# A change to a kernel

A Trainium2 kernel in raw Bass. Each change is traced through the code before it is run; then its result is given, and at the end why.

## The inputs

From the reference program:

~~~python
D_MODEL = 1024
BATCH = 1
SEQ = 512
DEPTH = 2
N_HEADS = 16
HEAD_DIM = D_MODEL // N_HEADS
D_FF = -(-8 * D_MODEL // (3 * 256)) * 256
N_A_LAYERS = DEPTH // 2
N_B_LAYERS = DEPTH - N_A_LAYERS
BLOCK = 128
ROPE_THETA = 10000.0
NORM_EPS = 1e-6
DILATED_BRANCHES = ((128, 1), (512, 4), (2048, 16))
DEPTH_2 = 1
HG_HEADS = 4
HG_KDIM = 128
HG_VDIM = 128
HG_KWIDTH = HG_HEADS * HG_KDIM
HG_WIDTH = HG_HEADS * HG_VDIM
DA_HEADS = 4
DA_HEAD_DIM = 64
DA_WIDTH = DA_HEADS * 2 * DA_HEAD_DIM
MIX_WIDTH = HG_WIDTH + DA_WIDTH
IN_SIZES = (HG_KWIDTH, HG_KWIDTH, HG_WIDTH, HG_WIDTH, DA_WIDTH, DA_WIDTH, DA_WIDTH)
IN_WIDTH = sum(IN_SIZES)
D_FF_2 = -(-8 * D_MODEL // (3 * 256)) * 256
CHUNK = 64
Q_BLOCK = 128
EPS = 1e-6
N_MOD = 6
_drawn_inputs = setup_inputs
def setup_inputs(seed=0):
    out = dict(first_inputs(seed))
    for name, value in second_inputs(seed + 1).items():
        if name != "x":
            out[name + "_2"] = value
    return out
def setup_inputs(seed=0):
    import zlib
    import numpy as np
    out = dict(_drawn_inputs(seed))
    spreads = {}
    factors = {'norm_mix': 3.272,
     'norm_kv': 8.0,
     'norm_ffn': 2.922,
     'norm_final': 2.708,
     'b_ada_2': 4.443,
     'norm1_w_2': 7.539,
     'hgrn_gnorm_w_2': 8.0,
     'diff_lambda_k1_2': 4.634,
     'diff_lambda_q2_2': 64.0,
     'diff_lambda_k2_2': 64.0,
     'diff_subln_w_2': 64.0,
     'norm2_w_2': 8.0,
     'final_norm_w_2': 7.678}
    for name, (base, spread) in spreads.items():
        noise = np.random.default_rng([zlib.crc32(name.encode()), seed]).standard_normal(out[name].shape)
        drawn = base * np.exp(spread * noise) if base else spread * noise
        out[name] = __import__('jax').numpy.asarray(drawn.astype(out[name].dtype))
    for name, factor in factors.items():
        out[name] = (out[name] * factor).astype(out[name].dtype)
    return out
~~~

## The kernel

This version passes the check below. Parts that the changes do not touch are left out, as marked.

~~~python
from contextlib import ExitStack
import concourse.bass as bass
import numpy as np
from concourse import mybir
P = 128
S = 512
D = 1024
KT = D // P
NB = S // P
F = 2816
FT = F // P
PAIRS = 8
HG = 4
EPS = 1e-6
UNIT = KT * P
# ... lines 16 to 25 left out
LEVELS = (64, 32, 16, 8, 4, 2, 1)
# ... lines 27 to 40 left out
DUO = [(kind, 0) for kind in "fqigvd"]
# ... lines 42 to 44 left out
UNIT_OF = {name: n for n, name in enumerate(DUO)}
BANK_OF = {"f": 7, "q": 6, "i": 7, "g": 6, "v": 7, "d": 6, "k": 6}
SOURCE = {"q": ("recur", 0), "f": ("recur", 1), "i": ("recur", 2), "g": ("recur", 3),
          "v": ("diff", 0), "d": ("diff", 1), "k": ("diff", 2)}
class Since:
    def __init__(self, sem, base):
        self.sem, self.base = sem, base
def wait(eng, signal, value):
    if isinstance(value, int) and value <= 0:
        return
    if isinstance(signal, Since):
        eng.wait_ge(signal.sem, value + signal.base)
    else:
        eng.wait_ge(signal, value)
class Units:
    def __init__(self, weights, count, body, ring, before, used, widths=None):
        self.weights, self.count, self.body, self.ring = weights, count, body, ring
        self.first, self.used = before, list(used)
        self.widths = widths or [KT] * body
        self.last = False
        self.places = tuple(range(ring))
# ... lines 66 to 70 left out
    def number(self, t, j):
        return t * self.body + (self.first + j)
# ... lines 73 to 77 left out
def build(nc, a, out):
    ctx = ExitStack()
    with ctx:
# ... lines 81 to 89 left out
        def sem(name):
            return ctx.enter_context(nc.semaphore(name))
# ... lines 92 to 94 left out
        xh = place("xh", [P, KT, S], F32R)
        xl = place("xl", [P, KT, S], F32R)
        raw = place("raw", [P, 4, UNIT], F32)
# ... lines 98 to 102 left out
        ones = place("ones", [P, P], F32)
        sqsum = place("sqsum", [P, S], F32)
        rstd = place("rstd", [P, S], F32)
        var = place("var", [P, S], F32)
# ... lines 107 to 112 left out
        tmp = [tmps[:, n] for n in range(5)]
        ada_w = [wada[:, :], tmps[:, 0:2].rearrange("p a b -> p (a b)")]
        ada_part = [tmps[:, 2, 0:P], tmps[:, 2, P:2 * P]]
        sq = [tmp[3], tmp[4]]
# ... lines 117 to 127 left out
        scale1, scale2 = small[:, 18:26], small[:, 26:34]
        peak, negpeak, mass, share = (small[:, 34 + 8 * n:42 + 8 * n] for n in range(4))
        work = small[:, 66:96]
        bias_parts, bias = small[:, 34:38], small[:, 38:40]
# ... lines 132 to 180 left out
        hq, hk = put("hq", [P, S], F32), put("hk", [P, S], F32)
# ... lines 182 to 186 left out
        qd, kd = put("qd", [P, S], F32), put("kd", [P, S], F32)
# ... lines 188 to 190 left out
        oraw = put("oraw", [P, S], F32)
        twin = place("twin", [P, S], F32, where["hgate1"])
        amat = place("amat", [P, NB, P], F32, nc_wada)
        qch = wada[:, S:2 * S]
        restart, elog_d, cum, hv, droot, onew = sqsum, tmp[0], tmp[1], tmp[2], tmp[3], tmp[4]
        xin = layout(region)("xin", [P, NB, D], F32)
        ps = ctx.enter_context(nc.psum_tensor("ps", [P, 8, S], F32))
# ... lines 198 to 201 left out
        mm_done = sem("mm_done")
        phases = []
        before, used = 0, [0] * 4
        for name, count, body, ring in (("qkv", 8, 3, 3), ("o_a", 2, 4, 4), ("gu0", 11, 4, 4), ("down0", 4, 6, 3),
                                        ("qkvb", 8, 3, 3), ("o_b", 2, 4, 4), ("gu1", 11, 4, 4), ("down1", 4, 6, 3),
                                        ("duo", 1, len(DUO), 4), ("mix", 2, 4, 4),
                                        ("gu2", 11, 4, 4), ("down2", 4, 6, 3)):
# ... lines 209 to 288 left out
        def product(pe, u, t, j, bank, hi, lo, k0=0, start=True, stop=True, ready=None, midway=None, part=None,
                    late=None, read=None):
            pe.wait_ge(lo_done, u.number(t, j) + 1)
            s, n = u.slot(j), u.widths[j]
            for k in range(n) if part is None else part:
                w = slice(k * P, (k + 1) * P)
                if k == 5 and midway is not None:
                    midway()
                if k == n - 1 and late is not None:
                    late()
                if callable(ready):
                    ready(k0 + k)
                elif ready is not None:
                    wait(pe, ready, k0 + k + 1)
                pe.matmul(ps[:, bank], whi[:, s, w], hi[:, k0 + k], start=start and k == 0, stop=False)
                pe.matmul(ps[:, bank], whi[:, s, w], lo[:, k0 + k], start=False, stop=False)
                mm = pe.matmul(ps[:, bank], wlo[:, s, w], hi[:, k0 + k], start=False,
                               stop=stop and k == n - 1)
                if read is not None and k < n - 1:
                    mm.then_inc(read, 1)
            if k == n - 1:
                mm.then_inc(mm_done, 1)
# ... lines 311 to 314 left out
        def column(name, k, n=1):
            at = VEC[name][0]
            return vec[:, bass.ds(k + at, n)] if not isinstance(k, int) else vec[:, at + k:at + k + n]
# ... lines 318 to 327 left out
        f_late, f_early = sem("f_late"), sem("f_early")
        f_sum, f_rstd, f_root = Since(e_total, 3), Since(e_rstd, 10 + NB), Since(e_root, 4)
# ... lines 330 to 336 stand in the diff
                 self.squared,
                 self.added,
                 self.total,
# ... lines 340 to 350 stand in the diff
            hold(act, r.h_new, m + 1)
            if gain is None:
                return
            act.activation(xh[:, m], h[:, m], ACT.Copy, scale=column(gain, m)).then_inc(r.x_hi.sem, 1)
        def raw_hi(act, r, m, scale):
            act.activation(xh[:, m], h[:, m], ACT.Copy, scale=scale[:, bass.ds(m, 1)]).then_inc(r.x_hi.sem, 1)
        def raw_lo(dve, r, m, scale):
            wait(dve, r.x_hi, m + 1)
            dve.scalar_tensor_tensor(xl[:, m], h[:, m], scale[:, bass.ds(m, 1)], xh[:, m].bitcast(F32),
                                     ALU.mult, ALU.subtract).then_inc(r.x_lo.sem, 1)
        def shift_high(act, n):
            act.wait_ge(ada_out, (1, 4)[n])
            act.activation(shifts[n][:, :, 0], mod[:, 24 * n:24 * n + KT], ACT.Copy).then_inc(shift_hi, 1)
        def shift_low(dve, n):
            dve.wait_ge(shift_hi, n + 1)
            dve.tensor_tensor(shifts[n][:, :, 1], mod[:, 24 * n:24 * n + KT], shifts[n][:, :, 0].bitcast(F32),
                              ALU.subtract).then_inc(shift_lo, 1)
        def shift_products(pe, u, n, bank):
            pe.wait_ge(shift_lo, n + 1)
            for j in range(2):
                pe.wait_ge(lo_done, u.number(0, j) + 1)
                for k in range(KT):
                    w = slice(k * P, (k + 1) * P)
                    for part in (whi, wlo):
                        mm = pe.matmul(ps[:, bank, 2 * j:2 * j + 2], part[:, u.slot(j), w], shifts[n][:, k, :],
                                       start=k == 0 and part is whi, stop=k == KT - 1 and part is wlo, skip_group_check=True)
                mm.then_inc(biased, 1)
        def biases(dve, n, bank, sign):
            dve.wait_ge(biased, 2 * n + 2)
            dve.tensor_copy(bias_parts, ps[:, bank, 0:4]).then_inc(bias_step, 1)
            dve.wait_ge(bias_step, 3 * n + 1)
            dve.tensor_scalar(bias[:, 0:1], bias_parts[:, 0:1], bias_parts[:, 1:2], sign, ALU.add, ALU.mult)\
               .then_inc(bias_step, 1)
            dve.tensor_scalar(bias[:, 1:2], bias_parts[:, 2:3], bias_parts[:, 3:4], 1.0, ALU.add, ALU.mult)\
               .then_inc(bias_step, 1)
# ... lines 386 to 393 left out
        def pool_squares(pool, r, prior, ada=None, tiles=KT):
            def load_ada(start, stop):
                for n in range(24 * ada + start, 24 * ada + min(stop, 24)):
                    wait(pool, ada_sum, n - 1)
                    pool.dma_start(ada_w[n % 2], a["ada"][n, :, :]).then_inc(ada_in[n % 2], 16)
            if ada is not None:
                wait(pool, (f0, f1)[ada].lo, FT)
                load_ada(0, 2)
            if prior is not None:
                wait(pool, prior.total, 1)
            pool.memset(sqsum[:, :], 0.0).then_inc(r.added.sem, 1)
            for m in range(tiles):
                if ada is not None:
                    load_ada(3 * m + 2, 3 * m + 5)
                wait(pool, r.squared, m + 1)
                wait(pool, r.added, m + 1)
                pool.tensor_tensor(sqsum[:, :], sqsum[:, :], sq[m % 2][:, :], ALU.add).then_inc(r.added.sem, 1)
        def twin_squares_pool(pool):
# ... lines 412 to 417 left out
            for m in range(KT):
                load_ada(3 * m + 2, 3 * m + 5)
                if 1 <= m < KT - 1:
# ... lines 421 to 423 left out
                    for sums, latest in (plain, gained):
                        pool.tensor_tensor(sums, sums, latest, ALU.add).then_inc(twin_added, 1)
        def total(pe, r, bank):
            wait(pe, r.added, KT + 1)
            pe.matmul(ps[:, bank], ones[:, :], sqsum[:, :], start=True, stop=True).then_inc(r.total.sem, 1)
        def root(act, r):
            wait(act, r.rstd, 1)
            act.activation(tmp[3][:, :], var[:, :], ACT.Ln).then_inc(r.root.sem, 1)
            wait(act, r.root, 1)
            act.activation(tmp[4][:, :], tmp[3][:, :], ACT.Exp, scale=-0.5).then_inc(r.root.sem, 1)
        def refine(dve, r, bank, dst=None):
            refine_var(dve, r, bank)
            refine_rest(dve, r, dst)
# ... lines 437 to 452 stand in the diff
        v_tok = sem("v_tok")
        z_done = sem("z_done")
# ... lines 455 to 466 left out
        class FeedForward:
            sems = [sem(f"ff_{n}") for n in ("gate", "up", "silu", "prod", "hi", "lo")]
            def __init__(self, before):
                (self.gate,
                 self.up,
                 self.silu,
                 self.prod,
                 self.hi, self.lo) = (Since(s, before * FT) for s in FeedForward.sems)
        f0, f1, f2 = FeedForward(0), FeedForward(1), FeedForward(2)
        class Softmax:
            def __init__(self, tag, rotary):
# ... lines 478 to 500 left out
        class HeadNorm:
            def __init__(self):
                self.copied = sem("hn_copied")
                self.squared = sem("hn_squared")
                self.total = sem("hn_total")
                self.steps = sem("hn_steps")
                self.root = sem("hn_root")
                self.gained = sem("hn_gained")
                self.scaled = sem("hn_scaled")
                self.hi, self.lo = sem("hn_hi"), sem("hn_lo")
# ... lines 511 to 514 left out
        ada_sum = sem("ada_sum")
        ada_done = sem("ada_done")
        ada_out = sem("ada_out")
        set_v, set_a = sem("set_v"), sem("set_a")
        y_hi, y_lo = sem("y_hi"), sem("y_lo")
        shift_hi, shift_lo = sem("shift_hi"), sem("shift_lo")
        biased, bias_step = sem("biased"), sem("bias_step")
        raw_scaled, raw_read = sem("raw_scaled"), sem("raw_read")
        read_before = {"1": 0, "2": KT - 1}
        twin_squared, twin_added = sem("twin_squared"), sem("twin_added")
        twin_total, twin_var, twin_root = Since(e_total, 1), Since(e_rstd, 5 + NB), Since(e_root, 2)
        n_scaled = {r: sem(f"n{r}_scaled") for r in ("x", "1", "2")}
        n_hi = {r: sem(f"n{r}_hi") for r in ("1", "2")}
        n_lo = {r: sem(f"n{r}_lo") for r in ("1", "2")}
        duo_out = sem("duo_out")
        tables_in, masks_in, alibi_in = sem("tables_in"), sem("masks_in"), [sem(f"alibi_in{i}") for i in range(2)]
        cleared = sem("cleared")
        turned, token = sem("turned"), sem("token")
        class Recurrence:
            def __init__(self):
                self.gate = sem("rc_gate")
                self.inverse = sem("rc_inverse")
                self.log = sem("rc_log")
                self.scan = sem("rc_scan")
                self.diff = sem("rc_diff")
                self.exp = sem("rc_exp")
                self.lev = sem("rc_lev")
                self.kch, self.qch = sem("rc_kch"), sem("rc_qch")
                self.level = sem("rc_level")
                self.pick = sem("rc_pick")
                self.cross = sem("rc_cross")
                self.crossed = sem("rc_crossed")
        class Difference:
            def __init__(self):
                self.scored = sem("df_scored")
                self.masked = sem("df_masked")
                self.peaked = sem("df_peaked")
                self.exped = sem("df_exped")
                self.shared = sem("df_shared")
                self.scaled = sem("df_scaled")
                self.mixed = sem("df_mixed")
                self.flipped = sem("df_flipped")
                self.flat = sem("df_flat")
# ... lines 558 to 574 left out
        def res_act(act, u, r, gain, rooted=True, begun=0, ada=None, raw=None, extra=None):
            per = 1 if u.body == 4 else 3
            def body(t, end=False):
                for j in range(u.body):
                    if not leading(t) or j >= begun:
                        split_hi(act, u, ahead(u, t, j, end))
                    if extra is not None and end and j == u.body - 1:
                        extra()
                    if ada is not None:
                        ada_scale(act, ada, t, j)
# ... lines 585 to 592 stand in the diff
                with act.Fori(1, u.count - 1) as t:
                    body(t)
# ... lines 595 to 600 stand in the diff
            def body(t, end=False):
                for j in range(u.body):
                    if not leading(t) or j >= begun:
                        split_lo(dve, u, ahead(u, t, j, end))
                    if extra is not None and end and j == u.body - 1:
                        extra()
                    final = end and j == u.body - 1
                    if ada is not None and not final:
                        ada_product(dve, ada, t, j)
                    if j % per == per - 1:
# ... lines 611 to 618 stand in the diff
                            dve.tensor_tensor(h[:, m], ps[:, bank], h[:, m], ALU.add).then_inc(r.h_new.sem, 1)
# ... lines 620 to 625 stand in the diff
                    if raw is not None and j % per == per - 1:
                        raw_lo(dve, r, m, raw)
            body(0)
# ... lines 629 to 634 left out
        def early_pe(pe, u, hi, lo, vacated):
            for j in range(2):
                if j:
                    vacated()
                product(pe, u, 0, j, EARLY[j], hi, lo, stop=False, part=range(KT - 1))
        def res_pe(pe, u, r, hi, lo, ready, ada=None, sum_now=True, twin=False, early=0, banks=EARLY):
            per = 1 if u.body == 4 else 3
            def body(t, end=False):
                for j in range(u.body):
# ... lines 644 to 659 left out
                    product(pe, u, t, j, j // per, hi, lo, k0, start=j % per == 0, stop=j % per == per - 1,
                            ready=ready if first else None)
# ... lines 662 to 674 left out
        def twin_totals(pe):
            pe.wait_ge(twin_squared, 2 * KT - 1)
            pe.matmul(ps[:, 7], ones[:, :], plain[1], start=False, stop=True).then_inc(twin_total.sem, 1)
            pe.wait_ge(twin_squared, 2 * KT)
            pe.matmul(ps[:, 6], ones[:, :], gained[1], start=False, stop=True).then_inc(twin_total.sem, 1)
        def ffn_act(act, u, f, raw=False):
# ... lines 681 to 700 left out
        def ffn_dve(dve, u, f, scaled=True, raw=False):
            def body(t):
                for j in range(4):
# ... lines 704 to 706 left out
                    if j % 2:
# ... lines 708 to 720 left out
                        if early:
                            dve.scalar_tensor_tensor(tmp[2 + i][:, :], tmp[2 + i][:, :], bias[:, 1:2], tmp[i][:, :],
                                                     ALU.add, ALU.mult).then_inc(f.prod.sem, 1)
# ... lines 724 to 732 left out
        def ffn_pe(pe, u, f, ready, behind_first=None):
            def body(t):
                for j in range(4):
                    wait(pe, f.up, 2 * t + (j // 2 - 1))
                    first = isinstance(t, int) and j == 0
                    product(pe, u, t, j, j, xh, xl, ready=ready if first else None)
                    if first and behind_first is not None:
                        total(pe, behind_first, 7)
# ... lines 741 to 743 left out
        def raw_ffn_pe(pe, u, f, r, key):
            def body(t):
# ... lines 746 to 756 stand in the diff
                body(t)
        def ada_scale(act, half, t, j):
            par = j % 2
            act.wait_ge(ada_in[par], t * 48 + 16 * ((24 * half + j) // 2 + 1))
            for k in range(KT):
                w = ada_w[par][:, k * P:(k + 1) * P]
                last = act.activation(w, w, ACT.Copy, scale=csil[:, k:k + 1])
            last.then_inc(ada_scaled, 1)
        def ada_product(dve, half, t, j):
# ... lines 766 to 768 left out
            dve.tensor_tensor(w[:, 0:4 * P], w[:, 0:4 * P], w[:, 4 * P:8 * P], ALU.add).then_inc(ada_half, 1)
            dve.wait_ge(ada_half, t * 12 + (2 * (24 * half + j) + 1))
            dve.tensor_tensor(w[:, 0:2 * P], w[:, 0:2 * P], w[:, 2 * P:4 * P], ALU.add).then_inc(ada_half, 1)
            dve.wait_ge(ada_half, t * 12 + (2 * (24 * half + j) + 2))
            wait(dve, ada_done, n - 1)
            dve.tensor_tensor(ada_part[par], w[:, 0:P], w[:, P:2 * P], ALU.add).then_inc(ada_sum, 1)
# ... lines 775 to 833 left out
        def twin_dve(dve, r):
# ... lines 835 to 838 left out
            dve.scalar_tensor_tensor(twin[:, :], ps[:, 6], 1.0 / D, var[:, :], ALU.mult, ALU.add).then_inc(twin_var.sem, 1)
# ... lines 840 to 842 left out
            dve.tensor_tensor(twin[:, :], twin[:, :], tmp[4][:, :], ALU.mult).then_inc(twin_var.sem, 1)
            wait(dve, twin_var, 3)
            dve.scalar_tensor_tensor(twin[:, :], twin[:, :], -0.5, tmp[4][:, :], ALU.mult, ALU.mult).then_inc(twin_var.sem, 1)
            wait(dve, twin_var, 4)
            dve.scalar_tensor_tensor(twin[:, :], twin[:, :], 1.5, tmp[4][:, :], ALU.add, ALU.mult).then_inc(twin_var.sem, 1)
        def modulate_dve(dve, key, scale, shift, factor, tmp):
            for m in range(KT):
                if m >= 2:
                    dve.wait_ge(n_lo[key], m - 1)
                    dve.wait_ge(n_hi[key], m - 1)
                dve.scalar_tensor_tensor(tmp[m % 2][:, :], h[:, m], scale[:, m:m + 1], factor[:, :],
                                         ALU.mult, ALU.mult).then_inc(n_scaled[key], 1)
                if m:
                    lower_dve(dve, key, shift, m - 1, tmp)
            lower_dve(dve, key, shift, KT - 1, tmp)
        def lower_dve(dve, key, shift, m, tmp):
# ... lines 859 to 868 stand in the diff
                else:
                    act.wait_ge(mm_done, u.number(0, 1) + 1)
                act.activation(xh[:, m], tmp[m % 2][:, :], ACT.Identity,
                               bias=mod[:, shift + m:shift + m + 1]).then_inc(n_hi[key], 1)
        def soft_pe(pe, u, s, vt, q, k, vtk, pr, prt):
            def a_(t):
# ... lines 875 to 887 left out
                mm.then_inc(s.turned, 1)
# ... lines 889 to 908 left out
        def soft_act(act, s, vtk, pr):
            def a_(t):
                for i in range(2):
# ... lines 912 to 917 left out
                    for b in range(NB):
                        w = (NB - b) * P
                        at = 4 * i + b
                        act.activation(pr[i][:, OFF[b]:OFF[b] + w], pr[i][:, OFF[b]:OFF[b] + w], ACT.Exp,
                                       bias=negpeak[:, at:at + 1], accum_out=mass[:, at:at + 1])\
# ... lines 923 to 975 left out
        def _(pool):
# ... lines 977 to 996 left out
            for t in range(HG):
                pool.wait_ge(duo_out, UNIT_OF["q", t] + 1)
                pool.wait_ge(rc.exp, 9 * t + 1)
                wait(pool, rc.cross, t)
                pool.tensor_tensor(qch, hq[:, :], elog_d, ALU.mult).then_inc(rc.qch, 1)
                for kind in "vd":
                    split_lo(pool, u, ahead(u, 0, UNIT_OF[kind, t], False), in_turn=True)
                if 1 <= t < HG - 1:
# ... lines 1005 to 1011 stand in the diff
            gains = VEC["mix0"][1]
            act.dma_start(vec[:, 0:gains], a["vectors"][:, 0:gains]).then_inc(const_in, 16)
# ... lines 1014 to 1027 left out
            def entry_copy(m):
                act.wait_ge(e_lo, m + 1)
                act.activation(h[:, m], ps[:, entry_bank(m)], ACT.Copy).then_inc(e_copied, 1)
            for m in range(KT):
                act.wait_ge(in_t, m + 1)
                act.activation(xh[:, m], ps[:, entry_bank(m)], ACT.Copy, scale=column("mix0", m)).then_inc(e_hi, 1)
# ... lines 1034 to 1104 left out
            def output_hi(s, t):
                flat_act(act, s, probt, t)
                hold(act, s.pv, t + 1)
                act.activation(oh[:, t], ps[:, 0 if closing(t) else 7], ACT.Copy).then_inc(s.hi, 1)
# ... lines 1109 to 1117 left out
            shift_high(act, 0)
            act.wait_ge(ada_out, 3)
            twin_squares_act(act, U["down1"], r1f, scale1)
# ... lines 1121 to 1123 left out
            def gate_out():
                act.wait_ge(raw_scaled, 1)
                act.wait_ge(bias_step, 3)
                act.activation(cum, kd[:, :], ACT.Exp, scale=-1.0, bias=bias[:, 0:1]).then_inc(duo_out, 1)
# ... lines 1128 to 1134 stand in the diff
                act.wait_ge(mm_done, u.number(0, UNIT_OF[kind, t]) + 1)
                act.activation(dst, ps[:, BANK_OF[kind]], function, **more).then_inc(duo_out, 1)
            def head_square(m, bank):
                act.wait_ge(valued, m + 1)
                wait(act, hn.lo, m)
                act.activation(onew, ps[:, bank], ACT.Square).then_inc(hn.squared, 1)
                act.activation(oraw[:, :], ps[:, bank], ACT.Copy).then_inc(hn.copied, 1)
            def head_root(m):
                act.wait_ge(hn.steps, 4 * m + 1)
                act.activation(droot, var[:, :], ACT.Ln).then_inc(hn.root, 1)
                act.wait_ge(hn.root, 2 * m + 1)
                act.activation(droot, droot, ACT.Exp, scale=-0.5).then_inc(hn.root, 1)
            def head_hi(m, tile):
                act.wait_ge(hn.scaled, m + 1)
                act.activation(oh[:, tile], onew, ACT.Copy).then_inc(hn.hi, 1)
            def token_out(m, bank, dst):
                act.wait_ge(turned, m + 1)
                wait(act, valued, m - 1)
                act.activation(dst[:, :, :].rearrange("p a b -> p (a b)"), ps[:, bank], ACT.Copy).then_inc(token, 1)
# ... lines 1154 to 1166 left out
            def decays(t, n):
# ... lines 1168 to 1172 left out
                key, query = halves(levels[:, n], LEVELS[n - 1])
                act.activation(key, key, ACT.Exp, scale=-1.0)
                act.activation(query, query, ACT.Exp).then_inc(rc.exp, 1)
# ... lines 1176 to 1182 left out
            for t in range(-1, HG):
                n = t + 1
                more = n < HG
                if t >= 1:
                    head_root(2 * t - 1)
                if t >= 0 and more:
                    high("f", n)
                if t >= 0:
                    act.wait_ge(rc.cross, t + 1)
                    act.activation(crossb[:, 0:4, :].rearrange("p a b -> p (a b)"), ps[:, 4], ACT.Copy)
                    act.activation(crossb[:, 4:6, :].rearrange("p a b -> p (a b)"), ps[:, 5, 0:2 * P], ACT.Copy)\
                       .then_inc(rc.crossed, 1)
                if more:
# ... lines 1196 to 1207 stand in the diff
                    head_hi(2 * t - 1, HG + t - 1)
                if t >= 0:
                    wait(act, df.scored, 8 * t)
# ... lines 1211 to 1216 stand in the diff
                    act.wait_ge(rc.scan, n + 1)
# ... lines 1218 to 1223 stand in the diff
                    wait(act, rc.qch, n)
                    wait(act, rc.lev, 7 * n)
                    wait(act, rc.level, 8 * n)
                    if n:
                        unit_out("q", n, ACT.Copy, hq[:, :])
                    else:
                        query_out()
                    decays(n, 0)
# ... lines 1232 to 1251 stand in the diff
                    token_out(2 * n, 4, vtok2)
                if t >= 0:
                    act.wait_ge(df.flipped, t + 1)
                    act.activation(dprob[1][:, :], tri_ps[0], ACT.Copy).then_inc(df.flat, 1)
                if more:
# ... lines 1257 to 1259 left out
                if more:
                    decays(n, 4)
                    decays(n, 5)
                    high("v", n)
                    act.wait_ge(turned, 2 * n + 1)
# ... lines 1265 to 1307 left out
        def _(dve):
# ... lines 1309 to 1458 left out
            wait(dve, r1a.rstd, 4)
            ffn_dve(dve, U["gu1"], f1)
            dve.wait_ge(ada_out, 1)
            dve.scalar_tensor_tensor(scale1, mod[:, 8:16], 1.0, column("norm1", 0, KT), ALU.add, ALU.mult)\
               .then_inc(ada_out, 1)
            dve.wait_ge(ada_out, 2)
            dve.tensor_tensor(scale1, scale1, column("final1", 0, KT), ALU.mult).then_inc(ada_out, 1)
            shift_low(dve, 0)
            dve.wait_ge(ada_out, 3)
            u = U["duo"]
            res_dve(dve, U["down1"], r1f, None, ada=1, refined=False, raw=scale1, extra=lambda: split_lo(dve, u, (0, 2)))
            twin_dve(dve, r1f)
            wait(dve, twin_var, 5)
# ... lines 1472 to 1486 stand in the diff
                dve.wait_ge(hn.total, m + 1)
                dve.tensor_scalar(var[:, :], ps[:, bank], 1.0 / P, EPS, ALU.mult, ALU.add).then_inc(hn.steps, 1)
            def head_rest(m):
                dve.wait_ge(hn.root, 2 * m + 2)
                dve.wait_ge(hn.steps, 4 * m + 1)
                dve.tensor_tensor(var[:, :], var[:, :], droot, ALU.mult).then_inc(hn.steps, 1)
                dve.wait_ge(hn.steps, 4 * m + 2)
                dve.scalar_tensor_tensor(var[:, :], var[:, :], -0.5, droot, ALU.mult, ALU.mult).then_inc(hn.steps, 1)
                dve.wait_ge(hn.steps, 4 * m + 3)
                dve.scalar_tensor_tensor(var[:, :], var[:, :], 1.5, droot, ALU.add, ALU.mult).then_inc(hn.steps, 1)
            def head_scale(m, t):
                dve.wait_ge(hn.steps, 4 * m + 4)
                dve.wait_ge(hn.copied, m + 1)
                if m % 2:
                    dve.scalar_tensor_tensor(onew, oraw[:, :], subln8, var[:, :], ALU.mult, ALU.mult).then_inc(hn.scaled, 1)
# ... lines 1502 to 1505 left out
                dve.wait_ge(duo_out, UNIT_OF["g", t] + 1)
                dve.tensor_tensor(onew, oraw[:, :], hgate[t % 2][:, :], ALU.mult).then_inc(hn.scaled, 1)
# ... lines 1508 to 1560 left out
            def level(t, those):
                for n in those:
                    dve.wait_ge(rc.exp, 9 * t + (n + 2))
                    dve.wait_ge(duo_out, UNIT_OF["q", t] + 1)
                    for part, source in zip(halves(levels[:, n], LEVELS[n - 1]), (hk, hq)):
                        ins = dve.tensor_tensor(part, part, halves(source[:, :], LEVELS[n - 1])[source is hq], ALU.mult)
                    ins.then_inc(rc.lev, 1)
# ... lines 1568 to 1584 left out
            def share_second(t):
# ... lines 1586 to 1590 left out
                for b in range(NB):
                    w = slice(OFF[b], OFF[b] + (NB - b) * P)
                    dve.tensor_scalar(dprob[1][:, w], dprob[1][:, w], share[:, 4 + b:5 + b], None, ALU.mult)\
                       .then_inc(df.scaled, 1)
            def mix_shares(t):
# ... lines 1596 to 1598 left out
                for b in range(NB):
                    w = slice(OFF[b], OFF[b] + (NB - b) * P)
                    dve.wait_ge(df.scaled, 4 * t + (b + 1))
                    dve.scalar_tensor_tensor(dprob[0][:, w], dprob[0][:, w], share[:, b:b + 1], dprob[1][:, w],
                                             ALU.mult, ALU.add).then_inc(df.mixed, 1)
            for t in range(-1, HG):
                n = t + 1
                more = n < HG
                if t >= 1:
                    head_var(2 * t - 1, 4)
                if t >= 0:
                    picks(t, range(4))
                if t >= 1:
# ... lines 1612 to 1637 stand in the diff
                    low("q", n)
                if t >= 0:
                    peaks(t, 0)
                    share_second(t)
                if more:
                    difference(n, (2, 3))
                else:
                    split_lo(dve, U["mix"], (0, 2), in_turn=True)
                    split_lo(dve, U["mix"], (0, 3))
# ... lines 1647 to 1662 stand in the diff
                if more:
                    difference(n, (6, 7))
                    level(n, (4,))
                    level(n, (5, 6))
                    level(n, (7,))
# ... lines 1668 to 1672 left out
            wait(dve, r1f.rstd, 4)
            res_dve(dve, U["mix"], r2a, None, modulation=16, regain="final1", begun=2, banks=EARLY_MIX, refined=False,
                    raw=scale2, extra=lambda: split_lo(dve, U["gu2"], (0, 2)))
            refine_var(dve, r2a, 7)
# ... lines 1677 to 1684 stand in the diff
            wait(dve, f_sum, 1)
            dve.tensor_scalar(last_var, ps[:, 6, 0:NB], 1.0 / D, EPS, ALU.mult, ALU.add).then_inc(f_rstd.sem, 1)
            wait(dve, f_root, 2)
# ... lines 1688 to 1692 left out
            dve.scalar_tensor_tensor(last_rstd, last_var, 1.5, last_root, ALU.add, ALU.mult).then_inc(f_rstd.sem, 1)
# ... lines 1694 to 1698 left out
        def _(pe):
# ... lines 1700 to 1827 left out
            ffn_pe(pe, U["gu1"], f1, r1a.x_lo, r1a)
            wait(pe, f1.up, FT - 1)
            res_pe(pe, U["down1"], r1f, acth, actl, f1.lo, ada=1, sum_now=False, twin=True)
            u = U["duo"]
            last_in = {6: None, 7: None}
# ... lines 1833 to 1845 stand in the diff
                last_in[bank] = j
                product(pe, u, 0, j, bank, xh, xl, ready=n_lo["1"] if j == 2 else None)
            def level_scores(t):
                for n in range(len(LEVELS) + 1):
# ... lines 1850 to 1852 left out
                    else:
                        keys, queries = hk, hq
# ... lines 1855 to 1864 left out
                    mm.then_inc(rc.level, 1)
# ... lines 1866 to 1876 left out
            def recur_values(t):
# ... lines 1878 to 1882 left out
                for c in range(NB):
# ... lines 1884 to 1887 left out
                    for kind, place_in, count in parts:
# ... lines 1889 to 1891 left out
                        source = crossb if kind == "cross" else amat
# ... lines 1893 to 1897 left out
            def scores(t):
                pe.wait_ge(duo_out, UNIT_OF["k", t] + 1)
                for b in (0, 1, 3, 2):
                    c = NB - 1 - b
                    w = (c + 1) * P
                    for i in (1, 0):
                        rows = slice(64 * i, 64 * i + 64)
                        pe.matmul(tri_ps[i][:, OFF[b]:OFF[b] + w], qd[rows, c * P:(c + 1) * P],
                                  kd[rows, 0:w], start=True, stop=True, skip_group_check=True).then_inc(df.scored, 1)
            def turn_values(kind, t, bank):
                pe.wait_ge(duo_out, UNIT_OF[kind, t] + 1)
                for b in range(NB):
                    mm = pe.transpose(ps[:, bank, b * P:(b + 1) * P], hv[:, b * P:(b + 1) * P], ident[:, :])
                mm.then_inc(turned, 1)
            def flips(t):
                pe.wait_ge(df.mixed, 4 * t + 4)
# ... lines 1914 to 1927 left out
            def head_sum(m, bank):
                pe.wait_ge(hn.squared, m + 1)
                pe.matmul(ps[:, bank], ones[:, :], onew, start=True, stop=True).then_inc(hn.total, 1)
# ... lines 1931 to 1934 left out
            for t in range(-1, HG):
                n = t + 1
                more = n < HG
# ... lines 1938 to 2003 left out
            for n in range(u.count * u.body):
# ... lines 2005 to 2011 left out
                product(pe, u, t, j, m % 2, acth, actl, 8 * (j % 3), start=j % 3 == 0, stop=j % 3 == 2,
                        ready=f2.lo if m == 0 else None)
# ... lines 2014 to 2018 left out
def tiles(w):
# ... lines 2020 to 2093 left out
~~~

## The check

Each version is built for the chip and then run in the instruction-level simulator with its race detector on. The run must end, and the outputs must be finite and agree with the reference within bounds. A version can fail by a data race, a semaphore race, a deadlock, NaN or inf, wrong values, a read of memory that it has not written, or a refusal by the build. The simulator fills memory that was never written with NaN and refuses most reads of bytes that still belong to an earlier tile.

## Change 1, to the kernel above

~~~diff
--- before.py
+++ after.py
@@ -330,7 +330,7 @@
         class Residual:
             sems = [sem(f"r_{n}") for n in ("h_new", "x_hi", "x_lo", "squared", "added", "total", "root", "rstd")]
             counts = [0] * 8
-            def __init__(self, summed=True, scaled=True, alone=True):
+            def __init__(self, summed=True, scaled=True, alone=True, added=KT):
                 (self.h_new,
                  self.x_hi,
                  self.x_lo,
@@ -340,11 +340,11 @@
                  self.root,
                  self.rstd,
                  ) = (Since(s, n) for s, n in zip(Residual.sems, Residual.counts))
-                more = (KT * summed, KT * scaled, KT * scaled, KT * alone, (KT + 1) * alone, 1 * alone, 2, 4)
+                more = (KT * summed, KT * scaled, KT * scaled, KT * alone, (added + 1) * alone, 1 * alone, 2, 4)
                 Residual.counts = [n + m for n, m in zip(Residual.counts, more)]
         r0a, r0f = Residual(), Residual()
         r1a, r1f = Residual(), Residual(alone=False)
-        r2a, r2f = Residual(), Residual(scaled=False)
+        r2a, r2f = Residual(added=KT - 1), Residual(scaled=False)
         def residual_hi(act, r, m, gain):
             if not isinstance(m, int) or m >= 2:
                 wait(act, r.added, m)
@@ -437,16 +437,17 @@
         def refine_var(dve, r, bank):
             wait(dve, r.total, 1)
             dve.tensor_scalar(var[:, :], ps[:, bank], 1.0 / D, EPS, ALU.mult, ALU.add).then_inc(r.rstd.sem, 1)
-        def refine_rest(dve, r, dst=None):
+        def refine_rest(dve, r, dst=None, guess=None):
             dst = rstd if dst is None else dst
+            guess = tmp[4] if guess is None else guess
             wait(dve, r.root, 2)
             wait(dve, r.rstd, 1)
-            dve.tensor_tensor(var[:, :], var[:, :], tmp[4][:, :], ALU.mult).then_inc(r.rstd.sem, 1)
+            dve.tensor_tensor(var[:, :], var[:, :], guess[:, :], ALU.mult).then_inc(r.rstd.sem, 1)
             wait(dve, r.rstd, 2)
-            dve.scalar_tensor_tensor(var[:, :], var[:, :], -0.5, tmp[4][:, :], ALU.mult, ALU.mult)\
+            dve.scalar_tensor_tensor(var[:, :], var[:, :], -0.5, guess[:, :], ALU.mult, ALU.mult)\
                .then_inc(r.rstd.sem, 1)
             wait(dve, r.rstd, 3)
-            dve.scalar_tensor_tensor(dst[:, :], var[:, :], 1.5, tmp[4][:, :], ALU.add, ALU.mult)\
+            dve.scalar_tensor_tensor(dst[:, :], var[:, :], 1.5, guess[:, :], ALU.add, ALU.mult)\
                .then_inc(r.rstd.sem, 1)
         qkv_out = sem("qkv_out")
         v_turned = sem("v_turned")
@@ -585,8 +586,11 @@
                     if j % per == per - 1:
                         m = t * (u.body // per) + (j // per)
                         residual_hi(act, r, m, gain)
+                        last = end and j == u.body - 1
+                        if raw is not None and not last:
+                            raw_hi(act, r, m, raw)
                         residual_sq(act, r, m, (j // per) % 2)
-                        if raw is not None:
+                        if raw is not None and last:
                             raw_hi(act, r, m, raw)
             body(0)
             if u.count > 2:
@@ -595,6 +599,9 @@
             body(u.count - 1, True)
             if rooted:
                 root(act, r)
+        def regained(dve, m, gain):
+            dve.scalar_tensor_tensor(h[:, m], h[:, m], column(gain, m), rstd[:, :], ALU.mult, ALU.mult)\
+               .then_inc(n_scaled["x"], 1)
         def res_dve(dve, u, r, gain, modulation=None, ada=None, regain=None, refined=True, put_off=False, begun=0, banks=EARLY,
                     raw=None, extra=None):
             per = 1 if u.body == 4 else 3
@@ -611,8 +618,8 @@
                         m = t * (u.body // per) + (j // per)
                         bank = banks[j] if begun and leading(t) else j // per
                         if regain is not None:
-                            dve.scalar_tensor_tensor(h[:, m], h[:, m], column(regain, m), rstd[:, :],
-                                                     ALU.mult, ALU.mult).then_inc(n_scaled["x"], 1)
+                            if m == 0:
+                                regained(dve, 0, regain)
                             dve.wait_ge(n_scaled["x"], m + 1)
                         dve.wait_ge(mm_done, u.number(t, j) + 1)
                         if modulation is None:
@@ -620,6 +627,8 @@
                         else:
                             dve.scalar_tensor_tensor(h[:, m], ps[:, bank], mod[:, bass.ds(m + modulation, 1)],
                                                      h[:, m], ALU.mult, ALU.add).then_inc(r.h_new.sem, 1)
+                        if regain is not None and m < KT - 1:
+                            regained(dve, m + 1, regain)
                         residual_lo(dve, r, m, gain)
                     if ada is not None and final and not put_off:
                         ada_product(dve, ada, t, j)
@@ -746,11 +755,16 @@
                 for j in range(4):
                     wait(pe, f.up, 2 * t + (j // 2 - 1))
                     product(pe, u, t, j, j, xh, xl, ready=n_lo[key] if leading(t) and j == 2 else None)
+            def two_totals():
+                wait(pe, r.added, KT)
+                pe.matmul(ps[:, 7], ones[:, :], sqsum[:, :], start=True, stop=False)
+                wait(pe, r.squared, KT)
+                pe.matmul(ps[:, 7], ones[:, :], sq[1], start=False, stop=True).then_inc(r.total.sem, 1)
             wait(pe, r.h_new, 5)
-            product(pe, u, 0, 0, 0, xh, xl, ready=r.x_lo, midway=lambda: total(pe, r, 7),
-                    late=lambda: shift_products(pe, u, 1, 5))
+            product(pe, u, 0, 0, 0, xh, xl, ready=r.x_lo, midway=two_totals)
             wait(pe, r.h_new, 6)
             product(pe, u, 0, 1, 1, xh, xl, read=raw_read)
+            shift_products(pe, u, 1, 5)
             for j in (2, 3):
                 product(pe, u, 0, j, j, xh, xl, ready=n_lo[key] if j == 2 else None)
             with pe.Fori(1, u.count) as t:
@@ -859,10 +873,8 @@
             dve.wait_ge(n_hi[key], m + 1)
             dve.scalar_tensor_tensor(xl[:, m], tmp[m % 2][:, :], mod[:, shift + m:shift + m + 1],
                                      xh[:, m].bitcast(F32), ALU.add, ALU.subtract).then_inc(n_lo[key], 1)
-        def modulate_act(act, key, shift, tmp, u, between=None):
+        def modulate_act(act, key, shift, tmp, u):
             for m in range(KT):
-                if m == 3 and between is not None:
-                    between()
                 act.wait_ge(n_scaled[key], m + 1)
                 if m < KT - 1:
                     act.wait_ge(raw_read, read_before[key] + m + 1)
@@ -1005,7 +1017,7 @@
                     pool.wait_ge(df.masked, 8 * t)
                     pool.dma_start(alibi[(t + 1) % 2][:, :], a["alibi"][:, t + 1, :]).then_inc(alibi_in[(t + 1) % 2], 16)
             pool.wait_ge(rc.scan, HG)
-            pool_squares(pool, r2a, None)
+            pool_squares(pool, r2a, None, tiles=KT - 1)
             pool_squares(pool, r2f, r2a, tiles=KT - 1)
         @block.scalar
         def _(act):
@@ -1128,7 +1140,7 @@
             def query_out():
                 act.wait_ge(raw_scaled, 2)
                 act.activation(hq[:, :], qd[:, :], ACT.Identity, bias=bias[:, 1:2]).then_inc(duo_out, 1)
-            modulate_act(act, "1", 0, (tmp[3], tmp[4]), u, gate_out)
+            modulate_act(act, "1", 0, (tmp[3], tmp[4]), u)
             def high(kind, t):
                 split_hi(act, u, ahead(u, 0, UNIT_OF[kind, t], False))
             def unit_out(kind, t, function, dst, **more):
@@ -1196,12 +1208,11 @@
                     wait(act, rc.exp, 9 * n)
                     if n:
                         unit_out("f", n, ACT.Exp, cum, scale=-1.0)
+                    else:
+                        gate_out()
                     gate_inverse(n)
                     if n == 0:
-                        act.wait_ge(n_lo["1"], KT)
-                        root(act, r1f)
-                        wait(act, r1f.root, 2)
-                        shift_high(act, 1)
+                        high("i", 0)
                 if t >= 0:
                     high("k", t)
                 if t >= 1:
@@ -1211,6 +1222,10 @@
                     unit_out("k", t, ACT.Copy, kd[:, :])
                 if more:
                     gate_log(n)
+                if n == 0:
+                    unit_out("i", 0, ACT.Copy, hv)
+                if t == 0:
+                    wait(act, r1f.rstd, 4)
                 if t >= 0:
                     head_square(2 * t, 7)
                 if more:
@@ -1218,6 +1233,8 @@
                     act.activation(elog_d, cum, ACT.Exp).then_inc(rc.exp, 1)
                     if n:
                         high("q", n)
+                    else:
+                        high("g", 0)
                 if t >= 0:
                     weights_of(t, 1)
                 if more:
@@ -1232,20 +1249,27 @@
                     decays(n, 1)
                 if t >= 0:
                     weights_of(t, 0)
-                if more:
+                if t >= 0 and more:
                     high("i", n)
-                else:
+                elif t >= 0:
                     split_hi(act, U["mix"], (0, 2))
                     split_hi(act, U["mix"], (0, 3), freed=3)
                 if t >= 0:
                     head_root(2 * t)
                 if more:
                     decays(n, 2)
-                    wait(act, turned, 2 * n)
-                    unit_out("i", n, ACT.Copy, hv)
+                    if n:
+                        wait(act, turned, 2 * n)
+                        unit_out("i", n, ACT.Copy, hv)
                     decays(n, 3)
+                if n == 0:
+                    act.activation(oraw[:, :], var[:, :], ACT.Ln).then_inc(r1f.root.sem, 1)
+                    wait(act, r1f.root, 1)
+                    act.activation(oraw[:, :], oraw[:, :], ACT.Exp, scale=-0.5).then_inc(r1f.root.sem, 1)
+                    shift_high(act, 1)
+                if t >= 0 and more:
+                    high("g", n)
                 if more:
-                    high("g", n)
                     act.preload_act_table_set(SILU)
                     wait(act, hn.scaled, 2 * n - 3)
                     unit_out("g", n, ACT.Silu, hgate[n % 2][:, :])
@@ -1472,15 +1496,16 @@
             def raw_out(kind, bank, dst):
                 dve.wait_ge(mm_done, u.number(0, UNIT_OF[kind, 0]) + 1)
                 dve.tensor_tensor(dst[:, :], ps[:, bank], twin[:, :], ALU.mult).then_inc(raw_scaled, 1)
-            raw_out("f", 2, kd)
-            biases(dve, 0, 5, -1.0)
-            modulate_dve(dve, "1", scale1, 0, twin, (tmp[3], tmp[4]))
             def stage_norm():
                 dve.tensor_scalar(var[:, :], var[:, :], 1.0 / EPS, None, ALU.mult).then_inc(r1f.rstd.sem, 1)
                 ada_evac(dve, 1)
                 dve.wait_ge(ada_out, 4)
                 dve.scalar_tensor_tensor(scale2, mod[:, 32:40], 1.0, column("norm2", 0, KT), ALU.add, ALU.mult)\
                    .then_inc(ada_out, 1)
+            modulate_dve(dve, "1", scale1, 0, twin, (tmp[3], tmp[4]))
+            biases(dve, 0, 5, -1.0)
+            raw_out("f", 2, kd)
+            stage_norm()
             def low(kind, t):
                 split_lo(dve, u, ahead(u, 0, UNIT_OF[kind, t], False), in_turn=kind == "f")
             def head_var(m, bank):
@@ -1612,26 +1637,27 @@
                     head_rest(2 * t - 1)
                 if t >= 0:
                     picks(t, range(4, 8))
+                if t == 0:
+                    refine_rest(dve, r1f, guess=oraw)
+                    shift_low(dve, 1)
                 if t >= 0 and more:
                     low("f", n)
                 if t >= 1:
                     head_scale(2 * t - 1, t - 1)
                 if more:
                     gate_first(n)
-                if n == 0:
-                    stage_norm()
                 if t >= 0:
                     split_lo(dve, u, ahead(u, 0, UNIT_OF["k", t], False), in_turn=not more)
                 if t >= 1:
                     head_lo(2 * t - 1, HG + t - 1)
                 if more:
                     gate_rest(n)
+                    if n == 0:
+                        low("i", 0)
                     scan(n)
                     difference(n, (0, 1))
                 if n == 0:
                     raw_out("q", 3, qd)
-                    refine_rest(dve, r1f)
-                    shift_low(dve, 1)
                 if t >= 0:
                     peaks(t, 1)
                 if t >= 0 and more:
@@ -1647,16 +1673,21 @@
                 if t >= 0:
                     head_var(2 * t, 3)
                     mix_shares(t)
+                if t >= 0 and more:
+                    low("i", n)
                 if more:
-                    low("i", n)
                     chunks(n)
                     difference(n, (4, 5))
                 if t >= 0:
                     head_rest(2 * t)
                     head_scale(2 * t, t)
                 if more:
-                    level(n, (1, 2))
-                    low("g", n)
+                    if n:
+                        level(n, (1, 2))
+                        low("g", n)
+                    else:
+                        low("g", n)
+                        level(n, (1, 2))
                     level(n, (3,))
                 if t >= 0:
                     head_lo(2 * t, t)
@@ -1677,8 +1708,8 @@
             split_lo(dve, U["gu2"], (0, 3))
             refine_rest(dve, r2a)
             wait(dve, r2a.rstd, 4)
+            modulate_dve(dve, "2", scale2, 24, rstd, (tmp[0], tmp[1]))
             biases(dve, 1, 5, 1.0)
-            modulate_dve(dve, "2", scale2, 24, rstd, (tmp[0], tmp[1]))
             dve.wait_ge(n_lo["2"], KT)
             ffn_dve(dve, U["gu2"], f2, scaled=False, raw=True)
             res_dve(dve, U["down2"], r2f, None, modulation=40, refined=False)
@@ -1833,13 +1864,13 @@
             def dense(kind, t):
                 bank, j = BANK_OF[kind], UNIT_OF[kind, t]
                 if j == 0:
-                    product(pe, u, 0, j, 2, xh, xl, ready=r1f.x_lo, midway=lambda: twin_totals(pe),
-                            late=lambda: shift_products(pe, u, 0, 5))
+                    product(pe, u, 0, j, 2, xh, xl, ready=r1f.x_lo, midway=lambda: twin_totals(pe))
                     for part_of in (4, 5):
                         ada_tile(pe, 1, 3, part_of)
                     return
                 if j == 1:
                     product(pe, u, 0, j, 3, xh, xl, read=raw_read)
+                    shift_products(pe, u, 0, 5)
                     return
                 if last_in[bank] is not None:
                     pe.wait_ge(duo_out, last_in[bank] + 1)
~~~

### Trace

1. Hunks in order.
 - `Residual` gains `added`; r2a now counts 8 on the shared `added` semaphore.
 - `refine_rest` gains `guess`, default tmp[4].
 - `res_act`: `raw_hi` goes before the square, except on the last tile.
 - `regained` is split out, one tile ahead, on h, rstd, n_scaled["x"].
 - `raw_ffn_pe`: `two_totals` on bank 7; `shift_products` (bank 5) moves behind product 1.
 - `modulate_act` loses `between`.
 - Pool: r2a sums 7 tiles.
 - ACT duo loop: `gate_out` goes into the loop; `high("i", 0)`, `unit_out("i", 0)` and `high("g", 0)` move earlier; the r1f root goes to oraw; `shift_high(1)` moves later.
 - DVE: `biases`, `raw_out("f")` and `stage_norm` come after or right behind `modulate_dve`; `refine_rest(r1f)` moves to t=0; low("i"/"g", 0) move.
 - DVE, "2": modulate before biases.
 - PE `dense`: `shift_products` for duo goes behind product 1.

2. Does r2a's sum still count right? `pool.memset(...).then_inc(r.added.sem, 1)` plus 7 adds gives 8, and `(added + 1)` is 8. `two_totals` waits `r.added, KT` = 8, then `r.squared, KT` = 8, and multiplies sq[1]. Tile 7 is j=3 of body 4, so index 3 % 2 = 1, which is sq[1]. Bank 7 gets start=True then start=False, with only bank 0 matmuls elsewhere. The ACT root that overwrites tmp[4] waits on r2a.rstd 1, which follows r2a.total. Closed.

3. Does `regained` keep its order? At m=0 it runs on tiles 0 and 1, at m=1 on tile 2, and at m=6 on tile 7. `dve.wait_ge(n_scaled["x"], m + 1)` precedes each use of h[:, m]. mix has count 2, so m is a Python int. rstd is ready by `wait(dve, r1f.rstd, 4)`. Closed.

4. `raw_hi` ahead of the square: both read h[:, m] after `hold(act, r.h_new, m + 1)`, and the counts per semaphore do not change. Closed.

5. Can slots 0 and 1 be re-split while the moved `shift_products` still reads them? For duo, the refills of those slots by `high("i", 0)` and `high("g", 0)` come after `gate_out`, which holds `act.wait_ge(bias_step, 3)`. That value follows `dve.wait_ge(biased, 2 * n + 2)`, hence the PE's reads. For gu2 the split lines in `ffn_act` are left out, so nothing is claimed there.

6. Does the loss of `between` cause a cycle? `modulate_act` needs n_scaled, raw_read and `mm_done` of unit 1. PE gives these before `shift_products`, which needs shift_lo 1, done before down1 on DVE. DVE then finds biased 2. No cycle.

7. Is var ready for `act.activation(oraw[:, :], var[:, :], ACT.Ln)`, which has no r1f.rstd wait of its own? Before it ACT passed query_out's `act.wait_ge(raw_scaled, 2)`. That increment comes from DVE's `raw_out("q", 3, qd)`, behind `stage_norm` on the same queue, and the Trainium skill's PSUM page calls that queue strict FIFO. DVE's read of oraw is protected by ACT's `wait(act, r1f.rstd, 4)` ahead of `head_square(0)`. DVE reaches that refine after picks of t=0, with root 2 already given in t=-1. Closed as far as the printed lines go.

8. hv is tmp[2], which is also `ada_part`. `unit_out("i", 0)` waits `mm_done` of unit 2, and PE issues `ada_tile(pe, 1, 3, 4)` and 5 before product 2. Closed.

9. duo_out is a running count, and consumers use `UNIT_OF[kind, t] + 1`. So does ACT still increment it in unit order? `DUO = [(kind, 0) for kind in "fqigvd"]` gives f=0, q=1, i=2, g=3. At n=0 the new ACT order is:
 - `gate_out()` : duo_out = 1 (f).
 - `gate_inverse(0)`, `high("i", 0)`, `gate_log(0)`.
 - `unit_out("i", 0, ACT.Copy, hv)` : duo_out = 2 (i).
 - wait rc.scan 1, then `act.activation(elog_d, cum, ACT.Exp).then_inc(rc.exp, 1)` : rc.exp = 1.
 - `high("g", 0)`.
 - `query_out()` : writes hq, duo_out = 3 (q).
 In the earlier code query_out came before i's copy, so the value 2 meant that hq was written. Now 2 means that hv was written.

10. Who waits on 2? Pool at t=0 has `pool.wait_ge(duo_out, UNIT_OF["q", t] + 1)`, that is 2, `pool.wait_ge(rc.exp, 9 * t + 1)`, that is 1, and `wait(pool, rc.cross, t)`, that is 0, which returns at once. Then `pool.tensor_tensor(qch, hq[:, :], elog_d, ALU.mult)` reads hq. Both conditions hold once elog_d is written, while query_out still stands behind `high("g", 0)` and `raw_scaled` 2. Nothing printed between Pool and query_out orders the read after the write. Pool's lines 977 to 996 are left out. The wait printed for this purpose is the one that no longer covers hq.

11. Do other waits on the value break? DVE `level` also waits rc.exp `9 * t + (n + 2)`; the increment that reaches this value comes from decays, after query_out on ACT, so it survives. `turn_values("i", 0)` waits 3, when both i and q are done. Bank 7's next use waits `last_in[bank] + 1` = 3, also covered. g at 4 is in order. From n=1 on, q precedes i again: `unit_out("q", n, ...)`, then i after decays 2. Only Pool's read at t=0 is exposed. The increments all come from ACT in one order, so the semaphore itself is not ambiguous.

12. Weighing. The counts, bank 7, the slots and the root's move hold by the printed lines. The fault is Pool's read of hq at t=0 against ACT's write in `query_out`, with no order between them on any schedule. Pool would also compute with stale hq, so qch would be wrong, but the unordered pair is met first by the race detector. The forecast is a data race on hq.

Verdict before the run: it fails with a data race (chance of passing: 6 in 100).

### Result

The version read memory that it had not written, or went out of bounds.

~~~text
RuntimeError: Attempt to read data for sbuf tensor hq_102 (id: 59) accessed memory that's potentially conflicting with
  - actl_70 (line 88, 
~~~

## Trying a fix

Steps 9 and 10 found it: at n=0 `duo_out` reaches 2 by writing hv, so hq_102 is read while its bytes still belong to actl_70. The message is cut and names no reader. Restoring q before i serves every waiter on 2, including any in left-out lines.

~~~diff
--- before.py
+++ after.py
@@ -1223,6 +1223,4 @@
                 if more:
                     gate_log(n)
-                if n == 0:
-                    unit_out("i", 0, ACT.Copy, hv)
                 if t == 0:
                     wait(act, r1f.rstd, 4)
@@ -1246,4 +1244,5 @@
                     else:
                         query_out()
+                        unit_out("i", 0, ACT.Copy, hv)
                     decays(n, 0)
                     decays(n, 1)
~~~

The count again runs f=1, q=2, i=3, g=4, so Pool's wait for 2 covers hq. The copy of i still precedes the decays, earlier than before the change. `query_out` needs rc.scan 1 and raw_scaled 2, and no printed DVE line before those waits for hv, so no cycle appears. The main risk is a second fault in the many other moves, behind left-out slot and bank waits. Chance of passing: 77 in 100.

The patched version passed the check.

The run confirms that putting q's count before i's removes the refused read; which engine read too early is not shown, and the patched version was not run on a chip. The patch cures the fault and adds no wait. It gives up the copy of i ahead of the `rc.scan` wait and `query_out`. `turn_values("i", 0)` and the next product on bank 7 wait for 3 in either order.

## Why change 1 failed

The deciding rule comes from the code: a wait on a running count covers a write that raises this count only if the count cannot reach the awaited value without that write's increment. Before the change `query_out` stood ahead of i's copy on ACT's queue, and that order made Pool's wait for 2 protect its read of hq. A chip can be harmed too: the Trainium skill's architecture page says that engines run in parallel and synchronise only through semaphores, so Pool could multiply leftover bytes.

The trace in hindsight. Steps 9 and 10 reached the cause; step 12 chose the wrong class. It said that Pool "would also compute with stale hq" and that "the unordered pair is met first by the race detector". Neither was checked: the first printed writer of hq at t=0 is `query_out`, the very instruction that is overtaken.

The line `twin = place("twin", [P, S], F32, where["hgate1"])` shows one tile laid over another, and the check states that most reads of bytes that still belong to an earlier tile are refused. A read reached before the tile's first write points to that refusal. Which tile lay beneath was not needed to see it.

Step 11's "Only Pool's read at t=0 is exposed" claims more than the print shows: PE's `level_scores` also reads hq (`keys, queries = hk, hq`), and its waits are left out. The patched version restores the order of the count, so it covers such a reader as well if that reader waits on `duo_out`. Step 6 says that PE gives all three of the things that `modulate_act` needs, but `n_scaled` is raised by DVE in `modulate_dve`; the step's conclusion does not change.

To carry over. When a change reorders increments of one running semaphore, recount what each awaited value now stands for. If the consumer that slips ahead reads a tile before its first write, a refused read of unwritten or foreign bytes may be reported in place of a data race.
